# A change to a kernel

A Trainium2 kernel in raw Bass. Each change is traced through the code before it is run; then its result is given, and at the end why.

## The inputs

From the reference program:

~~~python
D_MODEL = 1024
BATCH = 1
SEQ = 1024
DEPTH = 2
GRID_W = 64
CTX_LEN = 256
HEAD_DIM = 64
EPS = 1e-6
A_HEADS = 8
A_KV_HEADS = 2
A_GROUP = A_HEADS // A_KV_HEADS
A_Q = A_HEADS * HEAD_DIM
A_KV = A_KV_HEADS * HEAD_DIM
A_IN = A_Q + 2 * A_KV
Q_BLOCK = 128
ROPE_THETA = 10000.0
ROPE_FREQS = HEAD_DIM // 4
B_GROUPS = 8
B_CH = 64
B_WIDTH = B_GROUPS * B_CH
CHUNK = 128
C_HEADS = 8
C_W = C_HEADS * HEAD_DIM
NA_MAX_ROWS = 8
NA_COLS = 16
D_CH = 512
CONV_W = 31
MIX_WIDTH = A_Q + B_WIDTH
EVEN_IN = A_IN + 2 * B_WIDTH
ODD_IN = 3 * C_W + 2 * D_CH
N_EVEN = (DEPTH + 1) // 2
N_ODD = DEPTH // 2
N_EXPERTS = 16
N_GROUPS = 4
EXPERTS_PER_GROUP = N_EXPERTS // N_GROUPS
TOPK_GROUPS = 1
TOP_K = 2
D_EXPERT = 512
MOE_BLOCK = 256
kernel_name = 'hybrid_flow_backbone'
~~~

The reference program's inputs, by name, type and shape:

~~~text
x: float32 [1, 1024, 1024]
c: float32 [1, 1024]
ctx: float32 [1, 256, 1024]
c_ctx: float32 [1024]
router_w: float32 [1024, 16]
router_b: float32 [16]
ada_w: float32 [2, 1024, 6144]
ada_b: float32 [2, 6144]
norm1_g: float32 [2, 1024]
norm2_g: float32 [2, 1024]
ev_w_in: float32 [1, 1024, 1792]
ev_w_out: float32 [1, 1024, 1024]
a_q_norm: float32 [1, 64]
a_k_norm: float32 [1, 64]
b_v_norm: float32 [1, 512]
b_ws: float32 [1, 8, 128, 128]
b_bs: float32 [1, 8, 128]
od_w_in: float32 [1, 1024, 2560]
od_w_out: float32 [1, 1024, 1024]
c_q_norm: float32 [1, 64]
c_k_norm: float32 [1, 64]
c_rpb: float32 [1, 8, 15, 31]
d_dw: float32 [1, 31, 512]
d_dw_b: float32 [1, 512]
d_ln_g: float32 [1, 512]
d_ln_b: float32 [1, 512]
moe_w_gate: float32 [2, 16, 1024, 512]
moe_w_up: float32 [2, 16, 1024, 512]
moe_w_down: float32 [2, 16, 512, 1024]
~~~

## The kernel

This version passes the check below. Parts that the changes do not touch are left out, as marked.

~~~python
from contextlib import ExitStack
import numpy as np
import concourse.bass as bass
from concourse import mybir
F32 = mybir.dt.float32
F32R = mybir.dt.float32r
I32 = mybir.dt.int32
ALU = mybir.AluOpType
ACT = mybir.ActivationFunctionType
AX = mybir.AxisListType
P = 128
D = 1024
KD = D // P
SEQ, CTX = 1024, 256
LT, CT = SEQ // P, CTX // P
NT = LT + CT
HD = 64
GRID_W = 64
# ... lines 19 to 25 left out
NE, NGRP, EPG = 16, 4, 4
# ... lines 27 to 36 left out
def bc(ap, dim, n):
    v = ap.unsqueeze(dim)
    shape = list(v.shape)
    shape[dim] = n
    return v.to_broadcast(shape)
# ... lines 42 to 48 left out
class Phase:
    def __init__(self, nc, name):
        self.nc, self.name, self.ctx, self.sems = nc, name, ExitStack(), []
# ... lines 52 to 59 left out
    def sb(self, name, shape, dt=F32):
        return self.ctx.enter_context(self.nc.sbuf_tensor(f"{self.name}_{name}", shape, dt))
    def alias(self, name, other, shape, dt=F32):
        at = self.nc.lookup_mloc(other).addr
        return self.nc.alloc_sbuf_tensor_at(f"{self.name}_{name}", shape, dt, offset=at)
    def ps(self, name, shape, dt=F32):
        return self.ctx.enter_context(self.nc.psum_tensor(f"{self.name}_{name}", shape, dt))
    def sem(self, name):
        self.sems.append(self.nc.alloc_semaphore(f"{self.name}_{name}"))
        return self.sems[-1]
# ... lines 70 to 95 stand in the diff
                          ).then_inc(self.w_in[u % self.RING], 16)
    def product(self, pe, s):
        for i in range(KD):
            u = s * KD + i
            pe.wait_ge(self.w_in[u % self.RING], 16 * (u // self.RING + 1))
            for n in range(4):
                mm = self.nc.tensor.matmul(self.acc[s][self.group(n), :], self.k.sT[:, i, :], self.w[u % self.RING][:, n * 512:(n + 1) * 512],
                                           start=(i == 0), stop=(i == KD - 1))
            mm.then_inc(self.w_used, 1)
    def add_bias(self, dve, s):
        if s == 0:
            dve.wait_ge(self.b_in, 64)
        dve.wait_ge(self.w_used, KD * (s + 1))
        for n in range(4):
            self.nc.vector.tensor_tensor(self.row[self.group(n), s, :], self.acc[s][self.group(n), :], self.bias[self.group(n), s, :],
                                         ALU.add).then_inc(self.row_ready, 1)
# ... lines 112 to 121 stand in the diff
        cT = ph.sb("cT", [P, KD, 2])
        c_in, silu_done = ph.sem("c_in"), ph.sem("silu_done")
        with nc.Block() as block:
            @block.sync
            def _(sp):
                for v, src in enumerate((c[0, :], c_ctx)):
                    sp.dma_start(cT[:, :, v], src.rearrange("(k p) -> p k", p=P),
                                 allow_slow_non_contiguous=True).then_inc(c_in, 16)
                part.load(sp)
            @block.scalar
            def _(act):
                part.load_bias(act)
                act.wait_ge(c_in, 32)
                nc.scalar.activation(k.sT[:, :, :], cT[:, :, :], ACT.Silu).then_inc(silu_done, 1)
                for i in range(len(weights.pieces) + 1):
                    if i < len(weights.pieces):
                        weights.load(act, i, i + 1)
                    if i:
# ... lines 140 to 157 stand in the diff
                    part.add_bias(dve, s)
class NormStage:
    def __init__(self, ph, k, l, tiles, src_of, two_streams):
# ... lines 161 to 189 left out
    def load(self, sp, i):
        if i >= 2:
            sp.wait_ge(self.pt_full, 2 * (i - 1))
        sp.dma_start(self.x[i % 2][:, :], self.src_of(self.tiles[i])).then_inc(self.x_in[i % 2], 16)
# ... lines 194 to 252 left out
    def product(self, out, i, w_hi, w_lo, cols):
        a, b = cols
        hi, lo = self.hi[i % 2], self.lo[i % 2]
        for c in range(KD):
            for n, (l, r) in enumerate(((hi, w_hi), (hi, w_lo), (lo, w_hi))):
                mm = self.nc.tensor.matmul(out, l[:, c, :], r[:, c, a:b], start=(c == 0 and n == 0),
                                           stop=(c == KD - 1 and n == 2))
        return mm
# ... lines 261 to 271 left out
    def __init__(self, ph, name, chunks, cols, src_of, raw=None, ring=2):
        self.RAW = ring
        self.nc, self.cols, self.src_of = ph.nc, cols, src_of
        self.half = cols // 2
# ... lines 276 to 281 left out
    def load(self, sp, a=0, b=None):
        for i, (c, h) in list(enumerate(self.pieces))[a:b]:
            if i >= self.RAW:
                sp.wait_ge(self.lo_done, i - self.RAW + 1)
            sp.dma_start(self.raw[i % self.RAW][:, :], self.src_of(c)[:, h * self.half:(h + 1) * self.half]
                         ).then_inc(self.raw_in[i % self.RAW], 16)
# ... lines 288 to 302 left out
def project_even(nc, k, w, q_norm, k_norm, v_norm, ws, bs, rope):
    with Phase(nc, "pe") as ph:
# ... lines 305 to 322 left out
        kT_hi = ph.sb("kT_hi", [P, 2, P], F32R)
# ... lines 324 to 334 left out
        S = {x: ph.sem(x) for x in (
            "small_in bs_in rope_ready ws_ready gemm_q gemm_kv gemm_u gemm_v sq_q stat_q rqk_done qn_done v_copied "
            "r1_done r2_done q_ready k_ready q_out0 q_out1 kT_full kT_hi kT_done u_done vz_done sqv_done statv_done rv_done "
            "vn_done mix_full m_ready m_out0 m_out1 chain_v chain_p").split()}
# ... lines 339 to 341 left out
        with nc.Block() as block:
            @block.sync
            def _(sp):
                ns.load_columns(sp)
                for i in range(NT):
                    ns.load(sp, i)
                for p in range(2):
                    sp.wait_ge(q_out[p], 16 * (NT // 2))
                    sp.wait_ge(m_out[p], 16 * (NT // 2))
# ... lines 351 to 377 left out
                        nc.scalar.activation(k.v0[:, tiles[j], :], ps_kv[:, 128:256], ACT.Copy).then_inc(S["v_copied"], 1)
# ... lines 379 to 512 left out
            def _(pe):
# ... lines 514 to 536 left out
                for j in range(NT):
# ... lines 538 to 550 left out
                    ns.product(ps_kv[:, 0:256], j, w.hi, w.lo, (512, 768)).then_inc(S["gemm_kv"], 1)
# ... lines 552 to 554 left out
                    ns.product(ps_u[:, :], j, w.hi, w.lo, (768, 1280)).then_inc(S["gemm_u"], 1)
                    if j:
                        pe.wait_ge(S["vz_done"], j)
                    ns.product(ps_v[:, :], j, w.hi, w.lo, (1280, 1792)).then_inc(S["gemm_v"], 1)
# ... lines 559 to 565 stand in the diff
    NQ = SEQ // QT
    with Phase(nc, "pc") as ph:
# ... lines 568 to 571 left out
        acc = [ph.sb(f"acc{q}", [P, CC, QT]) for q in range(NQ)]
# ... lines 573 to 583 left out
        S = {x: ph.sem('conv_' + x) for x in (
# ... lines 585 to 590 stand in the diff
            @block.sync
            def _(sp):
# ... lines 593 to 598 stand in the diff
                    sp.wait_ge(S["silu_done"], CC * (q + 1))
                    sp.dma_start(k.mT_d.rearrange("(c p) t -> p c t", p=P)[:, :, q * QT:(q + 1) * QT], acc[q][:, :, :]
                                 ).then_inc(S["stored"], 16)
                sp.wait_ge(S["stored"], 16 * NQ)
            @block.scalar
            def _(act):
                act.dma_start(taps_in[:, :], dw).then_inc(S["taps_in"], 16)
# ... lines 606 to 646 left out
                for q in range(NQ):
# ... lines 648 to 650 left out
# ... lines 651 to 657 stand in the diff
                ns.root(pool, 0)
                for i in range(LT):
# ... lines 660 to 662 left out
                    if i < PC:
# ... lines 664 to 669 stand in the diff
                EARLY = 6
                def convolve(q, a, b):
                    dve.wait_ge(S["yT_done"], min(4 * q + 5, LT))
                    for t in range(a, b):
                        for c in DVE_CHUNKS:
                            src = yT[:, c, q * QT + t:q * QT + t + QT]
# ... lines 676 to 728 left out
            def _(pe):
# ... lines 730 to 764 left out
                for q in range(NQ):
# ... lines 766 to 777 left out
                    total(ps_mu[:, :], acc[q], "mu_full")
                    pe.wait_ge(S["squared"], q + 1)
# ... lines 780 to 796 stand in the diff
        sq = ph.sb("sq", [P, 2 * BW])
        stat, r = ph.sb("stat", [P, 2 * H]), ph.sb("r", [P, 2 * H])
# ... lines 799 to 805 stand in the diff
            return 16 * (5 * (j // 2 + 1) if j < LT else 5 * (LT // 2) + 3)
        def first(j):
# ... lines 808 to 810 left out
        with nc.Block() as block:
            @block.sync
            def _(sp):
                ns.load_columns(sp)
                ns.load(sp, 0)
# ... lines 816 to 829 stand in the diff
# ... lines 830 to 834 left out
                    if i:
# ... lines 836 to 844 left out
                        if j >= 2:
                            act.wait_ge(head_out[j % 2], stored(j - 2))
                        nc.scalar.activation(v[j % 2][:, :], ps_v[:, :], ACT.Copy).then_inc(S["v_copied"], 1)
                        act.wait_ge(S["kT_full"], i)
                        nc.scalar.activation(k_hi[j % 2][:, :, :], ps_kT[:, :].rearrange("p (c t) -> p c t", c=4), ACT.Copy
                                             ).then_inc(S["kT_hi"], 1)
                        if j < LT:
# ... lines 852 to 890 stand in the diff
# ... lines 891 to 894 left out
                    if i:
# ... lines 896 to 900 left out
                        nc.gpsimd.tensor_tensor(r[:, h0:], stat[:, h0:], bc(k.mhalf[:, 0], 1, 2 * H - h0), ALU.pow
                                                ).then_inc(S["r_done"], 1)
                        pool.wait_ge(S["qk_done"], i)
# ... lines 904 to 918 stand in the diff
# ... lines 919 to 997 left out
        self.steps, self.first, self.last = [], {}, {}
# ... lines 999 to 1005 left out
        nt = len(self.tiles)
        for what in self.prepare(0):
# ... lines 1008 to 1021 left out
        for _, what in self.finish(nt - 1):
# ... lines 1023 to 1033 left out
    def finish(self, i):
        return [(1, ('normal', i)), (3, ('mixed', i)), (5, ('out', i, 0)), (8, ('out', i, 1)), (11, ('square', i)), (12, ('mean', i)),
                (13, ('norm', i)), (16, ('h', i, 0)), (16, ('h', i, 1)), (18, ('router', i))]
# ... lines 1037 to 1044 left out
    def event(self, what, *a):
        if what in ('q', 'max', 'shift', 'mixed', 'h'):
            b = self.next_bank
            self.banks[(what, *a)] = (b, self.uses[b])
            self.uses[b] += 1
            self.next_bank = 1 - b
        if what == 'drain':
            self.drains[a] = len(self.drains)
        self.events.append((what, *a))
def attend_even(nc, k, w_out):
    plan = EvenPlan()
    tiles, steps, nt = plan.tiles, plan.steps, len(plan.tiles)
# ... lines 1057 to 1068 left out
        gain, sums, total, aT = ph.sb("gain", [P, D]), ph.sb("sums", [P, 512]), ph.sb("total", [P, 512]), ph.sb("aT", [P, 512])
# ... lines 1070 to 1078 left out
        zero = ph.sb("zero", [P, D])
# ... lines 1080 to 1083 left out
        S = {n: ph.sem(n) for n in (
            "q_in m_in x_in rows_in rows_ready rw_in rw_hi_done rw_ready ones_ready copied scored exp_done valued drained q_hi q_lo max_done "
            "nmx_zero nmx_done shifted summed aT_ready a_hi a_lo m_hi g_full tmp_ready x_added x_stored sq_done ms_done rstd_done "
            "n_scaled h_ready h_stored h_hi router_full router_done zero_ready zeroed").split()}
# ... lines 1088 to 1420 left out
class OddPlan:
    def __init__(self):
        self.units = [(h, g) for h in range(8) for g in range(2)]
        self.steps, self.first, self.last = [], {}, {}
# ... lines 1425 to 1440 left out
        for s in range(2):
            self.event('scores', s)
        nu = len(self.units)
        for u in range(nu):
            for s in range(self.first[u], self.last[u] + 1):
# ... lines 1446 to 1453 stand in the diff
                    self.event('weights', s // 4)
                if s + 2 < len(self.steps):
# ... lines 1456 to 1461 stand in the diff
                (0, kt, 0 if kt < 7 else 1, min(kt - 1, 2) if kt < 4 else 4) for kt in range(2 * g, 2 * g + 6)]
# ... lines 1463 to 1467 left out
    def event(self, what, *a):
        if what in ('max', 'shift'):
            b = self.next_bank
            self.banks[(what, *a)] = (b, self.uses[b])
            self.uses[b] += 1
            self.next_bank = 1 - b
        self.events.append((what, *a))
# ... lines 1475 to 1481 stand in the diff
        vo = [ph.sb(f"vo{p}", [P, NT, 2, HD]) for p in range(2)]
        edge = [ph.sb(f"edge{p}", [P, 2, 10 * GRID_W]) for p in range(2)]
        edgeT = [ph.sb(f"edgeT{p}", [P, 2, 10 * GRID_W]) for p in range(2)]
        inner = [ph.sb(f"inner{p}", [P, 10 * GRID_W + CT * P]) for p in range(2)]
        innerT = [ph.sb(f"innerT{p}", [P, 10 * GRID_W]) for p in range(2)]
        sb = [ph.sb(f"sb{i}", [P, 512]) for i in range(2)]
# ... lines 1488 to 1491 left out
        sums, total = ph.sb("sums", [P, 2, 512]), ph.sb("total", [P, 2, 512])
# ... lines 1493 to 1496 left out
        S = {n: ph.sem(n) for n in ("filled filled_pool nmx_done shifted scored added exp_done valued drained inverted a_ready a_hi a_lo").split()}
        head_in = [ph.sem(f"head_in{p}") for p in range(2)]
        t_full = [ph.sem(f"t_full{i}") for i in range(2)]
        t_read = [ph.sem(f"t_read{i}") for i in range(2)]
        def full(eng, what, *x):
            b, n = plan.banks[(what, *x)]
            eng.wait_ge(t_full[b], n + 1)
            return ps_t[b], t_read[b]
        def emptied(eng, what, *x):
            b, n = plan.banks[(what, *x)]
            eng.wait_ge(t_read[b], n + 1)
        def head_ready(eng, h):
            eng.wait_ge(head_in[h % 2], 16 * LOADS * (h // 2 + 1))
# ... lines 1510 to 1519 stand in the diff
                        sp.wait_ge(S["valued"], plan.last[2 * (h - 2) + 1] + 1)
# ... lines 1521 to 1538 stand in the diff
                    act.dma_start(vo[h][:, :, h, :], k.v_d.rearrange("(t p) (h d) -> h p t d", p=P, d=HD)[h]).then_inc(head_in[h], 16)
# ... lines 1540 to 1576 left out
            def _(pool):
# ... lines 1578 to 1584 left out
                for ev in plan.events:
# ... lines 1586 to 1594 left out
                            load_w(i + w.RAW)
# ... lines 1596 to 1602 stand in the diff
                        nc.gpsimd.tensor_tensor(a[:, :], total[:, g, :], sums[:, g, :], ALU.mult).then_inc(S["a_ready"], 1)
                        pool.wait_ge(S["a_hi"], n)
                        c = slice(g * 512, (g + 1) * 512)
                        nc.gpsimd.tensor_tensor(k.a_lo[:, h // 2, c], a[:, :], as_f32(k.a_hi[:, h // 2, c]), ALU.subtract).then_inc(S["a_lo"], 1)
            @block.vector
            def _(dve):
                for p in range(2):
                    nc.vector.memset(as_f32(k1[p][HD:HD + 1, :]), 1.0).then_inc(S["filled"], 1)
# ... lines 1611 to 1623 left out
                for ev in plan.events:
# ... lines 1625 to 1649 left out
                    elif what == 'scores':
# ... lines 1651 to 1659 left out
                            dve.wait_ge(S["exp_done"], before + 1)
# ... lines 1661 to 1670 stand in the diff
# ... lines 1671 to 1740 left out
        S = {n: ph.sem(n) for n in (
            "rows_in rows_ready rw_in rw_hi_done rw_ready m_hi m_lo g_full tmp_ready x_added sq_done ms_done rstd_done n_scaled h_ready "
            "h_full h_hi h_lo router_full router_done").split()}
# ... lines 1744 to 1747 left out
                def load(i):
                    p = i % 2
                    if i >= 2:
                        sp.wait_ge(S["m_lo"], i - 1)
                        sp.wait_ge(x_out[p], 16 * (i // 2))
                        sp.wait_ge(S["n_scaled"], i - 1)
                    sp.dma_start(m[p][:, :, :], k.mT_d.rearrange("(c p) t -> p c t", p=P)[:, :, i * P:(i + 1) * P]).then_inc(m_in[p], 16)
                    sp.dma_start(x[p][:, :], k.stream_mid(i)).then_inc(x_in[p], 16)
# ... lines 1756 to 1901 left out
    def __init__(self, ph, w_gate, w_up, w_down):
        self.gate, self.up, self.down = w_gate, w_up, w_down
        self.gu = [ph.sb(f"gu{p}", [P, KD, 2 * F]) for p in range(2)]
        self.d = ph.sb("d", [P, KF, D])
        self.gu_in, self.d_in = [ph.sem(f"gu_in{p}") for p in range(2)], ph.sem("d_in")
# ... lines 1907 to 1913 left out
def route(nc, k, l, nt, raw, lower, count, token, ada_w, ada_b):
    with Phase(nc, f"ro{l}") as ph:
        aff, sel = ph.sb("aff", [P, nt, NE]), ph.sb("sel", [P, nt, NE])
        bias = ph.sb("bias", [P, NE])
# ... lines 1918 to 1921 left out
        zero = ph.sb("zero", [P, max_blocks(nt) + 1], I32)
# ... lines 1923 to 1929 left out
        before = ph.sb("before", [P, nt, NE])
# ... lines 1931 to 1937 left out
        consts_in, bias_in, aff_done, chain_v = ph.sem("consts_in"), ph.sem("bias_in"), ph.sem("aff_done"), ph.sem("chain_v")
# ... lines 1939 to 1945 stand in the diff
                sp.dma_start(bias[:, :], k.router_b.partition_broadcast(P)).then_inc(consts_in, 16)
# ... lines 1947 to 1950 left out
                if part:
                    part.load(sp)
# ... lines 1953 to 1959 stand in the diff
            @block.scalar
            def _(act):
                nc.scalar.activation(aff[:, :, :], k.logits[:, 0:nt, :], ACT.Sigmoid).then_inc(aff_done, 1)
                if part:
                    part.load_bias(act)
            @block.vector
            def _(dve):
# ... lines 1967 to 2025 left out
                step(tt(before[:, :, :], before[:, :, :], bc(cum[1][:, :], 1, nt), ALU.add))
                for j in range(2):
                    step(tt(cand[:, :, :], before[:, :, :], one[j][:, :, :], ALU.mult))
# ... lines 2029 to 2035 stand in the diff
                pe.wait_ge(both_ready, 1)
                pe.wait_ge(ones_ready, 1)
                b = both[:, :, :].rearrange("p t e -> p (t e)")
# ... lines 2039 to 2045 stand in the diff
                nc.gpsimd.memset(ones[:, :], 1.0).then_inc(ones_ready, 1)
                nc.gpsimd.memset(zero[:, :], 0).then_inc(zero_ready, 1)
                pool.wait_ge(zero_ready, 1)
                pool.dma_start(k.slot_d[l].rearrange("(p c) o -> p (c o)", p=P), zero[:, :]).then_inc(zeroed, 16)
# ... lines 2050 to 2056 left out
def experts(nc, k, l, raw, nt):
    most = max_blocks(nt)
    with Phase(nc, f"ex{l}") as ph:
# ... lines 2060 to 2063 left out
        at, nil = (ph.sb(x, [P, 1], I32) for x in ("at", "nil"))
# ... lines 2065 to 2073 left out
        S = {n: ph.sem(n) for n in "slots_in slots_float slots_full slots_ready at_ready x_in g_full gu_full silu_done h_ready h_full h_hi h_lo x_hi gu_hi_done gu_ready d_hi_done d_ready y_out".split()}
# ... lines 2075 to 2101 left out
        with nc.Block() as block:
# ... lines 2103 to 2163 left out
                def store(n):
                    for i in range(2):
                        act.wait_ge(y_read[i], n + 2)
                    act.dma_start(k.y_d.rearrange("(b p) d -> b p d", p=P)[bass.ds(within(n, most - 1), 1)].rearrange("b p d -> (b p) d"),
                                  y[:, :]).then_inc(S["y_out"], 16)
# ... lines 2169 to 2262 left out
            def _(pe):
# ... lines 2264 to 2272 left out
                def product(out, a_hi, a_lo, b_hi, b_lo, chunks, cols):
                    for c in range(chunks):
                        for j, (a, b) in enumerate(((a_hi, b_hi), (a_hi, b_lo), (a_lo, b_hi))):
                            mm = nc.tensor.matmul(out, a[:, c, :], b[:, c, cols], start=(c == 0 and j == 0),
                                                  stop=(c == chunks - 1 and j == 2))
                    return mm
# ... lines 2279 to 2313 left out
                def keep(e, p, n):
# ... lines 2315 to 2321 stand in the diff
        gate = ph.sb("gate", [P, nv, D])
        x = [ph.sb(f"x{p}", [P, D]) for p in range(2)]
        y = [[ph.sb(f"y{j}{p}", [P, D]) for p in range(2)] for j in range(2)]
        gate_in, chain_v = ph.sem("gate_in"), ph.sem("chain_v")
        x_in = [ph.sem(f"x_in{p}") for p in range(2)]
# ... lines 2327 to 2337 stand in the diff
                            sp.wait_ge(out[i % 2], 16 * (i // 2))
                        sp.dma_start(x[i % 2][:, :], k.x_d[i * P:(i + 1) * P, :]).then_inc(x_in[i % 2], 16)
                    if i:
                        j = i - 1
                        if j < nt:
# ... lines 2343 to 2358 stand in the diff
                    for j in range(2):
                        if i >= 2:
                            pool.wait_ge(done, i - 1)
                        pool.indirect_dma_start(y[j][i % 2][:, :], None, k.y_d,
                                                bass.IndirectOffsetOnAxis(k.dest[:, j, i:i + 1], 0)).then_inc(y_in[j][i % 2], 16)
            @block.vector
            def _(dve):
                step = chain(dve, chain_v)
                dve.wait_ge(gate_in, 16 * nv)
                for i in range(nt):
# ... lines 2369 to 2375 left out
                    dve.wait_ge(x_in[p], 16 * (i // 2 + 1))
# ... lines 2377 to 2382 stand in the diff
        'moe_w_gate', 'moe_w_up', 'moe_w_down']
# ... lines 2384 to 2395 left out
    skew = []
    for query, key in ((col, col + x - (P // 2 - 1)), (col + x - (P // 2 - 1), col)):
        first = np.clip(query - 8, 0, GRID_W - 16)
# ... lines 2399 to 2404 left out
def build(nc, t, out, stop=None):
    k = Kit()
    k.norm1_g, k.norm2_g, k.router_w, k.router_b = t['norm1_g'], t['norm2_g'], t['router_w'], t['router_b']
    def dram(name, shape, dt=F32):
        return nc.dram_tensor(name, shape, dt).ap()
# ... lines 2410 to 2416 left out
    k.spare_d = dram("spare_d", [1, D])
    k.slot_d = [dram(f"slot_d{l}", [(max_blocks(n) + 1) * P, 1], I32) for l, n in enumerate((NT, LT))]
    k.kh_d, k.kl_d = dram("kh_d", [BW, NT * P]), dram("kl_d", [BW, NT * P])
# ... lines 2420 to 2425 stand in the diff
    def stream_mid(tile):
        return k.x_d[tile * P:(tile + 1) * P, :]
    k.stream_in, k.stream_mid = stream_in, stream_mid
    with ExitStack() as ctx:
# ... lines 2430 to 2436 left out
            def _(sp):
                sp.dma_start(k.ident[:, :], t['k_ident']).then_inc(const_in, 16)
                sp.wait_ge(const_in, 16)
            @block.gpsimd
            def _(pool):
                nc.gpsimd.memset(k.mhalf[:, :], -0.5)
# ... lines 2443 to 2457 left out
        with ExitStack() as keep:
# ... lines 2459 to 2471 stand in the diff
            w = SplitWeights(ph, "w", KD, D, lambda i: t['od_w_out'][0][i * P:(i + 1) * P, :])
# ... lines 2473 to 2494 left out
~~~

## The check

Each version is built for the chip and then run in the instruction-level simulator with its race detector on. The run must end, and the outputs must be finite and agree with the reference within bounds. A version can fail by a data race, a semaphore race, a deadlock, NaN or inf, wrong values, a read of memory that it has not written, or a refusal by the build. The simulator fills memory that was never written with NaN and refuses most reads of bytes that still belong to an earlier tile.

## Change 1, to the kernel above

~~~diff
--- before.py
+++ after.py
@@ -70,26 +70,28 @@
 def as_f32(ap):
     return ap.bitcast(F32)
 class ModulationPart:
-    SETS, COLS = 3, 2 * D
-    def __init__(self, ph, k, l, ada_w, ada_b, ring):
+    COLS = 2 * D
+    def __init__(self, ph, k, l, ada_w, ada_b, ring, sets=(0, 1, 2)):
         nc = ph.nc
+        self.sets, self.units = sets, len(sets) * KD
         self.nc, self.k, self.l, self.ada_w, self.ada_b, self.RING = nc, k, l, ada_w, ada_b, ring
         self.w = [ph.sb(f"mod_w{i}", [P, self.COLS]) for i in range(ring)]
-        self.bias = ph.sb("mod_bias", [P, self.SETS, 512])
-        self.row = ph.sb("mod_row", [P, self.SETS, 512])
-        self.acc = [ph.ps(f"mod_acc{s}", [P, 512]) for s in range(self.SETS)]
+        self.bias = ph.sb("mod_bias", [P, len(sets), 512])
+        self.row = ph.sb("mod_row", [P, len(sets), 512])
+        self.acc = [ph.ps(f"mod_acc{s}", [P, 512]) for s in sets]
         self.b_in = ph.sem("mod_b_in")
         self.w_in = [ph.sem(f"mod_w_in{i}") for i in range(ring)]
         self.w_used, self.row_ready, self.stored = ph.sem("mod_w_used"), ph.sem("mod_row_ready"), ph.sem("mod_stored")
     def group(self, n):
         return slice(32 * n, 32 * n + 2)
     def load_bias(self, eng):
-        b = self.ada_b[self.l, :].rearrange("(s n c) -> n s c", s=self.SETS, n=4)
+        a, b = self.sets[0] * self.COLS, (self.sets[-1] + 1) * self.COLS
+        rows = self.ada_b[self.l, a:b].rearrange("(s n c) -> n s c", s=len(self.sets), n=4)
         for n in range(4):
-            eng.dma_start(self.bias[self.group(n), :, :], b[n].partition_broadcast(2)).then_inc(self.b_in, 16)
-    def load(self, eng):
-        for u in range(self.SETS * KD):
-            s, i = divmod(u, KD)
+            eng.dma_start(self.bias[self.group(n), :, :], rows[n].partition_broadcast(2)).then_inc(self.b_in, 16)
+    def load(self, eng, a=0, b=None):
+        for u in range(a, self.units if b is None else b):
+            s, i = self.sets[u // KD], u % KD
             if u >= self.RING:
                 eng.wait_ge(self.w_used, u - self.RING + 1)
             eng.dma_start(self.w[u % self.RING][:, :], self.ada_w[self.l, i * P:(i + 1) * P, s * self.COLS:(s + 1) * self.COLS]
@@ -112,10 +114,10 @@
     def store(self, eng, s):
         for n in range(4):
             eng.wait_ge(self.row_ready, 4 * s + n + 1)
-            c = s * self.COLS + n * 512
+            c = self.sets[s] * self.COLS + n * 512
             eng.dma_start(self.k.mod_d[self.l, :, c:c + 512], self.row[self.group(n), s, :]).then_inc(self.stored, 16)
     def finish(self, eng):
-        eng.wait_ge(self.stored, 16 * 4 * self.SETS)
+        eng.wait_ge(self.stored, 16 * 4 * len(self.sets))
 def modulation(nc, k, c, c_ctx, ada_w, ada_b, weights):
     with Phase(nc, "mod") as ph:
         part = ModulationPart(ph, k, 0, ada_w, ada_b, 4)
@@ -140,18 +142,18 @@
                         weights.round_hi(act, i - 1, i)
             @block.gpsimd
             def _(pool):
-                for s in range(part.SETS):
+                for s in range(len(part.sets)):
                     part.store(pool, s)
                 part.finish(pool)
             @block.tensor
             def _(pe):
                 pe.wait_ge(silu_done, 1)
-                for s in range(part.SETS):
+                for s in range(len(part.sets)):
                     part.product(pe, s)
             @block.vector
             def _(dve):
                 piece = 0
-                for s in range(part.SETS):
+                for s in range(len(part.sets)):
                     while piece < min(len(weights.pieces), 6 * (s + 1)):
                         weights.rest_lo(dve, piece, piece + 1)
                         piece += 1
@@ -559,7 +561,7 @@
                 finish(NT - 1)
 def conv_weights(ph, w_in):
     return SplitWeights(ph, "w", KD, 2 * BW, lambda i: w_in[i * P:(i + 1) * P, 3 * BW:5 * BW])
-def project_conv(nc, k, w, dw, dw_b, ln_g, ln_b):
+def project_conv(nc, k, w, dw, dw_b, ln_g, ln_b, rpbs, skews):
     CC = BW // P
     QT = 4 * P
     PC = 2
@@ -585,6 +587,11 @@
             "diag_ready eps_ready prod_full prod_done taps_in taps_full taps_ready cols_in mean_ready zero_ready gemm_a gemm_g sg_done y_ready yT_full yT_done conv_done "
             "mu_full centred squared var_full var_ready root_done normed silu_done stored").split()}
         ns.tile_used = S["gemm_g"]
+        PART = 8
+        bias_rows = [ph.sb(f"bias_rows{o}", [8 * 15, P]) for o in range(2)]
+        skew = [ph.sb(f"skew{i}", [8 * 15, PART, P]) for i in range(2)]
+        rows = [ph.sb(f"rows{i}", [8 * 15, PART, P]) for i in range(2)]
+        R = {x: ph.sem('rows_' + x) for x in ("zero", "bias_in", "skew_in0", "skew_in1", "made", "out0", "out1")}
         DVE_CHUNKS = list(range(PC, CC))
         ND = len(DVE_CHUNKS)
         with nc.Block() as block:
@@ -593,6 +600,9 @@
                 ns.load_columns(sp)
                 ns.load(sp, 0)
                 ns.load(sp, 1)
+                sp.wait_ge(R["zero"], 2)
+                for o in range(2):
+                    sp.dma_start(bias_rows[o][:, P // 2 - 16:P // 2 + 15], rpbs[o].rearrange("h r c -> (h r) c")).then_inc(R["bias_in"], 16)
                 for i in range(2, LT):
                     ns.load(sp, i)
                 for q in range(NQ):
@@ -651,7 +661,27 @@
                     silu(q)
             @block.gpsimd
             def _(pool):
+                def load_skew(n):
+                    o, part = divmod(n, GRID_W // PART)
+                    pool.dma_start(skew[n % 2][:, :, :].rearrange("p c x -> p (c x)"),
+                                   skews[o, part * PART * P:(part + 1) * PART * P].partition_broadcast(8 * 15)).then_inc(R[f"skew_in{n % 2}"], 16)
+                def mask_rows(n):
+                    o, part = divmod(n, GRID_W // PART)
+                    pool.wait_ge(R[f"skew_in{n % 2}"], 16 * (n // 2 + 1))
+                    if n >= 2:
+                        pool.wait_ge(R[f"out{n % 2}"], 16 * (n // 2))
+                    nc.gpsimd.tensor_tensor(rows[n % 2][:, :, :], skew[n % 2][:, :, :], bc(bias_rows[o][:, :], 1, PART), ALU.add
+                                            ).then_inc(R["made"], 1)
+                    pool.wait_ge(R["made"], n + 1)
+                    pool.dma_start(k.rows_d[o].rearrange("h r c x -> (h r) c x")[:, part * PART:(part + 1) * PART, :], rows[n % 2][:, :, :]
+                                   ).then_inc(R[f"out{n % 2}"], 16)
+                    if n + 2 < 2 * GRID_W // PART:
+                        load_skew(n + 2)
                 nc.gpsimd.memset(mean_w[:, :], 1.0 / BW).then_inc(S["mean_ready"], 1)
+                for o in range(2):
+                    nc.gpsimd.memset(bias_rows[o][:, :], 0.0).then_inc(R["zero"], 1)
+                for n in range(2):
+                    load_skew(n)
                 nc.gpsimd.memset(eps[:, :], EPS).then_inc(S["eps_ready"], 1)
                 for a in (0, HALO + SEQ):
                     nc.gpsimd.memset(yT[:, :, a:a + HALO], 0.0).then_inc(S["zero_ready"], 1)
@@ -664,6 +694,11 @@
                         pool.wait_ge(S["taps_ready"], 1)
                         nc.gpsimd.tensor_tensor(diag[i][:, :, :], bc(k.ident[:, :], 1, CONV), bc(taps[:, i, :], 2, P), ALU.mult
                                                 ).then_inc(S["diag_ready"], 1)
+                pool.wait_ge(R["bias_in"], 32)
+                for n in range(2 * GRID_W // PART):
+                    mask_rows(n)
+                for p in range(2):
+                    pool.wait_ge(R[f"out{p}"], 16 * GRID_W // PART)
             @block.vector
             def _(dve):
                 step_count = [0]
@@ -780,17 +815,13 @@
                     if q:
                         pe.wait_ge(S["var_ready"], q)
                     total(ps_var[:, :], sq, "var_full")
-def project_odd(nc, k, w_in, q_norm, k_norm, rpbs, skews):
+def project_odd(nc, k, w_in, q_norm, k_norm):
     H = BW // HD
     with Phase(nc, "po") as ph:
         w = SplitWeights(ph, "w", KD, 3 * BW, lambda i: w_in[i * P:(i + 1) * P, 0:3 * BW])
         tiles = list(range(NT))
         ns = NormStage(ph, k, 1, tiles, k.stream_mid, True)
         gains = ph.sb("gains", [P, 2, HD])
-        bias_rows = [ph.sb(f"bias_rows{o}", [8 * 15, P]) for o in range(2)]
-        PART = 8
-        skew = [ph.sb(f"skew{i}", [8 * 15, PART, P]) for i in range(2)]
-        rows = [ph.sb(f"rows{i}", [8 * 15, PART, P]) for i in range(2)]
         q_hi, k_hi = ([ph.sb(f"{n}{i}", [P, 4, P], F32R) for i in range(2)] for n in ("q_hi", "k_hi"))
         q_lo, k_lo = ([ph.sb(f"{n}{i}", [P, 4, P], F32R) for i in range(2)] for n in ("q_lo", "k_lo"))
         v = [ph.sb(f"v{i}", [P, BW]) for i in range(2)]
@@ -799,7 +830,7 @@
         qk = ph.sb("qk", [P, 2 * BW])
         ps_q, ps_k, ps_v, ps_kT, ps_qT = (ph.ps(f"ps_{x}", [P, BW]) for x in ("q", "k", "v", "kT", "qT"))
         S = {x: ph.sem('head_' + x) for x in ("gains_in gemm_q gemm_k gemm_v sq_done sums_done stat_done r_done qk_done q_ready k_ready "
-                                    "v_copied rows_zero rows_in skew_in rows_made rows_out kT_full kT_hi kT_done qT_full qT_hi qT_done").split()}
+                                    "v_copied tables_out kT_full kT_hi kT_done qT_full qT_hi qT_done").split()}
         ns.tile_used = S["gemm_v"]
         head_out = [ph.sem(f"head_out{i}") for i in range(2)]
         def stored(j):
@@ -816,14 +847,33 @@
                 ns.load(sp, 1)
                 for n, src in enumerate((q_norm, k_norm)):
                     sp.dma_start(gains[:, n, :], src.partition_broadcast(P)).then_inc(S["gains_in"], 16)
-                sp.wait_ge(S["rows_zero"], 2)
-                for o in range(2):
-                    sp.dma_start(bias_rows[o][:, P // 2 - 16:P // 2 + 15], rpbs[o].rearrange("h r c -> (h r) c")).then_inc(S["rows_in"], 16)
+                def tables(h):
+                    for o in range(2):
+                        for half in range(2):
+                            s = slice(half * GRID_W, (half + 1) * GRID_W)
+                            for dst, r0, n in ((k.inner_d[o, h, s, :], (3, 4)[o], 8), (k.edge_d[o, h, s, 0, :], (5, 1)[o] - half, 10),
+                                               (k.edge_d[o, h, s, 1, :], (1, 5)[o] - half, 10)):
+                                ap = bass.AP(k.rows_d.tensor, ((o * 8 + h) * 15 + r0) * GRID_W * P + P // 2 - 1,
+                                             [[P - 1, GRID_W], [GRID_W * P, n], [1, GRID_W]])
+                                sp.dma_start(dst.rearrange("p (s c) -> p s c", s=n), ap).then_inc(S["tables_out"], 16)
                 w.load(sp)
                 for i in range(2, NT):
                     ns.load(sp, i)
+                    tables(i - 2)
+                sp.wait_ge(S["tables_out"], 16 * 12 * 8)
             @block.scalar
             def _(act):
+                def store_heads(j):
+                    p, t = j % 2, slice(j * P, (j + 1) * P)
+                    act.wait_ge(S["kT_done"], j + 1)
+                    parts = [(k.kh_d, k_hi), (k.kl_d, k_lo)]
+                    if j < LT:
+                        act.wait_ge(S["qT_done"], j + 1)
+                        parts += [(k.qh_d, q_hi), (k.ql_d, q_lo)]
+                    for dst, src in parts:
+                        act.dma_start(dst[:, t].rearrange("(c p) t -> p c t", p=P), as_f32(src[p][:, :, :])).then_inc(head_out[p], 16)
+                    act.wait_ge(S["v_copied"], j + 1)
+                    act.dma_start(k.v_d[t, :], v[p][:, :]).then_inc(head_out[p], 16)
                 ns.square(act, 0)
                 for i in range(NT + 1):
                     if i < NT:
@@ -852,39 +902,13 @@
                             act.wait_ge(S["qT_full"], i)
                             nc.scalar.activation(q_hi[j % 2][:, :, :], ps_qT[:, :].rearrange("p (c t) -> p c t", c=4), ACT.Copy,
                                                  scale=HD ** -0.5).then_inc(S["qT_hi"], 1)
+                        if j:
+                            store_heads(j - 1)
+                store_heads(NT - 1)
+                for p in range(2):
+                    act.wait_ge(head_out[p], stored(NT - 2 + p))
             @block.gpsimd
             def _(pool):
-                def store_heads(j):
-                    p, t = j % 2, slice(j * P, (j + 1) * P)
-                    pool.wait_ge(S["kT_done"], j + 1)
-                    parts = [(k.kh_d, k_hi), (k.kl_d, k_lo)]
-                    if j < LT:
-                        pool.wait_ge(S["qT_done"], j + 1)
-                        parts += [(k.qh_d, q_hi), (k.ql_d, q_lo)]
-                    for dst, src in parts:
-                        pool.dma_start(dst[:, t].rearrange("(c p) t -> p c t", p=P), as_f32(src[p][:, :, :])).then_inc(head_out[p], 16)
-                    pool.wait_ge(S["v_copied"], j + 1)
-                    pool.dma_start(k.v_d[t, :], v[p][:, :]).then_inc(head_out[p], 16)
-                def load_skew(n):
-                    o, part = divmod(n, GRID_W // PART)
-                    pool.dma_start(skew[n % 2][:, :, :].rearrange("p c x -> p (c x)"),
-                                   skews[o, part * PART * P:(part + 1) * PART * P].partition_broadcast(8 * 15)).then_inc(S["skew_in"], 16)
-                def mask_rows(n):
-                    o, part = divmod(n, GRID_W // PART)
-                    pool.wait_ge(S["rows_in"], 32)
-                    pool.wait_ge(S["skew_in"], 16 * (n + 1))
-                    if n >= 2:
-                        pool.wait_ge(S["rows_out"], 16 * (n - 1))
-                    nc.gpsimd.tensor_tensor(rows[n % 2][:, :, :], skew[n % 2][:, :, :], bc(bias_rows[o][:, :], 1, PART), ALU.add
-                                            ).then_inc(S["rows_made"], 1)
-                    pool.wait_ge(S["rows_made"], n + 1)
-                    pool.dma_start(k.rows_d[o].rearrange("h r c x -> (h r) c x")[:, part * PART:(part + 1) * PART, :], rows[n % 2][:, :, :]
-                                   ).then_inc(S["rows_out"], 16)
-                    if n + 1 < 2 * GRID_W // PART:
-                        load_skew(n + 1)
-                for o in range(2):
-                    nc.gpsimd.memset(bias_rows[o][:, :], 0.0).then_inc(S["rows_zero"], 1)
-                load_skew(0)
                 ns.root(pool, 0)
                 pool.wait_ge(S["gains_in"], 32)
                 for i in range(NT + 1):
@@ -904,15 +928,6 @@
                         if j < LT:
                             nc.gpsimd.tensor_tensor(per_head(qk[:, 0:BW]), per_head(qk[:, 0:BW]), bc(gains[:, 0, :], 1, H),
                                                     ALU.mult).then_inc(S["q_ready"], 1)
-                        if j:
-                            store_heads(j - 1)
-                            for n in (2 * j - 2, 2 * j - 1):
-                                if n < 2 * GRID_W // PART:
-                                    mask_rows(n)
-                store_heads(NT - 1)
-                pool.wait_ge(S["rows_out"], 16 * 2 * GRID_W // PART)
-                for p in range(2):
-                    pool.wait_ge(head_out[p], stored(NT - 2 + p))
             @block.vector
             def _(dve):
                 ns.prepare_columns(dve)
@@ -1446,8 +1461,11 @@
                 at = s - self.first[u]
                 if u + 1 < nu and at < 4:
                     self.event('max', u + 1, at)
-                if at == 2 and u and self.units[u - 1][0] % 2:
-                    self.event('normal', u - 1)
+                if u and self.units[u - 1][0] % 2:
+                    if 2 <= at < 6:
+                        self.event('invert', u - 1, at - 2)
+                    if at == 6:
+                        self.event('normal', u - 1)
                 if u + 1 < nu and at == 6:
                     self.event('shift', u + 1)
                 if s % 4 == 3 and s // 4 < 16:
@@ -1456,6 +1474,8 @@
                     self.event('scores', s + 2)
                 self.event('values', s)
             self.event('drain', u)
+        for c in range(4):
+            self.event('invert', nu - 1, c)
         self.event('normal', nu - 1)
     def local(self, g):
         return [(0, kt, max(kt - 2, 0) if kt > 3 else 0, min(kt + 3, 4)) if g == 0 else
@@ -1475,7 +1495,7 @@
 def attend_odd(nc, k, w):
     plan = OddPlan()
     units, steps = plan.units, plan.steps
-    LOADS = 19
+    LOADS = 13
     with Phase(nc, "at1") as ph:
         kb, k1 = ([ph.sb(f"{n}{p}", [P, NT * P], F32R) for p in range(2)] for n in ("kb", "k1"))
         qb, qr = ([ph.sb(f"{n}{p}", [P, SEQ], F32R) for p in range(2)] for n in ("qb", "qr"))
@@ -1510,10 +1530,12 @@
         with nc.Block() as block:
             @block.sync
             def _(sp):
-                def rows(dst, o, h, r0, n):
-                    ap = bass.AP(k.rows_d.tensor, ((o * 8 + h) * 15 + r0) * GRID_W * P + P // 2 - 1,
-                                 [[P - 1, GRID_W], [GRID_W * P, n], [1, GRID_W]])
-                    sp.dma_start(dst.rearrange("p (s c) -> p s c", s=n), ap).then_inc(head_in[h % 2], 16)
+                def tables(h, o, edges, inners, first):
+                    p = h % 2
+                    for half in range(2):
+                        s, a = slice(half * GRID_W, (half + 1) * GRID_W), (first + half) * GRID_W
+                        sp.dma_start(inners[p][s, a:a + 8 * GRID_W], k.inner_d[o, h, s, :]).then_inc(head_in[p], 16)
+                    sp.dma_start(edges[p][:, :, :], k.edge_d[o, h]).then_inc(head_in[p], 16)
                 for h in range(8):
                     p = h % 2
                     if h >= 2:
@@ -1521,18 +1543,10 @@
                     r = slice(h * HD, (h + 1) * HD)
                     for dst, src in ((qb[p][0:HD, :], k.qh_d), (qb[p][HD:P, :], k.qh_d), (kb[p][0:HD, :], k.kh_d), (kb[p][HD:P, :], k.kl_d)):
                         sp.dma_start(as_f32(dst), src[r, :]).then_inc(head_in[p], 16)
-                    for half in range(2):
-                        s = slice(half * GRID_W, (half + 1) * GRID_W)
-                        rows(inner[p][s, half * GRID_W:(half + 8) * GRID_W], 0, h, 3, 8)
-                        for g, r0 in enumerate((5, 1)):
-                            rows(edge[p][s, g, :], 0, h, r0 - half, 10)
+                    tables(h, 0, edge, inner, 0)
                     sp.dma_start(as_f32(qr[p][0:HD, :]), k.ql_d[r, :]).then_inc(head_in[p], 16)
                     sp.dma_start(as_f32(k1[p][0:HD, :]), k.kh_d[r, :]).then_inc(head_in[p], 16)
-                    for half in range(2):
-                        s = slice(half * GRID_W, (half + 1) * GRID_W)
-                        rows(innerT[p][s, (half + 1) * GRID_W:(half + 9) * GRID_W], 1, h, 4, 8)
-                        for g, r0 in enumerate((1, 5)):
-                            rows(edgeT[p][s, g, :], 1, h, r0 - half, 10)
+                    tables(h, 1, edgeT, innerT, 1)
             @block.scalar
             def _(act):
                 for h in range(2):
@@ -1596,7 +1610,7 @@
                     elif what == 'normal':
                         h, g = units[i]
                         n = h // 2 * 2 + g + 1
-                        pool.wait_ge(S["inverted"], n)
+                        pool.wait_ge(S["inverted"], 4 * n)
                         if n > 1:
                             pool.wait_ge(S["a_lo"], n - 1)
                             pool.wait_ge(S["a_hi"], n - 1)
@@ -1661,10 +1675,10 @@
                         dve.wait_ge(S["scored"], s + 1)
                         nc.vector.tensor_tensor(sb[(m - 1) % 2][:, 0:n], ps_s[s % 2][:, 0:n], tab[:, slot * GRID_W:slot * GRID_W + n], ALU.add
                                                 ).then_inc(S["added"], 1)
-                    elif what == 'normal':
-                        h, g = units[i]
+                    elif what == 'invert':
+                        (h, g), c = units[i], slice(ev[2] * P, (ev[2] + 1) * P)
                         dve.wait_ge(S["drained"], i + 1)
-                        nc.vector.reciprocal(sums[:, g, :], sums[:, g, :]).then_inc(S["inverted"], 1)
+                        nc.vector.reciprocal(sums[:, g, c], sums[:, g, c]).then_inc(S["inverted"], 1)
             @block.tensor
             def _(pe):
                 def bank(what, *x):
@@ -1939,7 +1953,7 @@
         both_ready, sums_full, dest_ready = ph.sem("both_ready"), ph.sem("sums_full"), ph.sem("dest_ready")
         zero_ready, zeroed, scattered = ph.sem("zero_ready"), ph.sem("zeroed"), ph.sem("scattered")
         ones_ready = ph.sem("ones_ready")
-        part = ModulationPart(ph, k, 1, ada_w, ada_b, 8) if l == 0 else None
+        part = ModulationPart(ph, k, 1, ada_w, ada_b, 8, (0,)) if l == 0 else None
         with nc.Block() as block:
             @block.sync
             def _(sp):
@@ -1953,7 +1967,7 @@
                 raw.load_d(sp, 0)
                 raw.load_gu(sp, 1, 1)
                 if part:
-                    for s in range(part.SETS):
+                    for s in range(len(part.sets)):
                         part.store(sp, s)
                     part.finish(sp)
                 sp.wait_ge(consts_in, 64)
@@ -2029,7 +2043,7 @@
                     step(red(dest[:, j], cand[:, :, :], AX.X, ALU.add))
                 nc.vector.tensor_copy(k.dest[:, :, 0:nt], dest[:, :, :]).then_inc(dest_ready, 1)
                 if part:
-                    for s in range(part.SETS):
+                    for s in range(len(part.sets)):
                         part.add_bias(dve, s)
             @block.tensor
             def _(pe):
@@ -2039,7 +2053,7 @@
                 nc.tensor.matmul(ps_before[:, :], low[:, :], b, start=True, stop=True)
                 nc.tensor.matmul(ps_total[:, :], ones[:, :], b, start=True, stop=True).then_inc(sums_full, 1)
                 if part:
-                    for s in range(part.SETS):
+                    for s in range(len(part.sets)):
                         part.product(pe, s)
             @block.gpsimd
             def _(pool):
@@ -2315,7 +2329,7 @@
                     total[0] = one(e, p, n)
                 for_experts(pe, keep)
                 lower(total[0] - 1, NE - 1)
-def combine(nc, k, l, nt, w=None):
+def combine(nc, k, l, nt, w=None, ada=None):
     last = nt == LT
     with Phase(nc, f"co{l}") as ph:
         nv = 1 if last else 2
@@ -2327,11 +2341,13 @@
         y_in = [[ph.sem(f"y_in{j}{p}") for p in range(2)] for j in range(2)]
         out = [ph.sem(f"out{p}") for p in range(2)]
         done = ph.sem("done")
+        part = ModulationPart(ph, k, 1, *ada, 6, (1, 2)) if ada else None
         with nc.Block() as block:
             @block.sync
             def _(sp):
                 for v in range(nv):
                     sp.dma_start(gate[:, v, :], k.mod_d[l, v, G2 * D:(G2 + 1) * D].partition_broadcast(P)).then_inc(gate_in, 16)
+                placed = 0
                 for i in range(nt + 2):
                     if i < nt:
                         if i >= 2:
@@ -2343,16 +2359,31 @@
                             sp.wait_ge(done, j + 1)
                             dst = k.out[0, j * P:(j + 1) * P, :] if last else k.x_d[j * P:(j + 1) * P, :]
                             sp.dma_start(dst, x[j % 2][:, :]).then_inc(out[j % 2], 16)
+                    if part:
+                        some = 2 * (i + 1) if i < nt else part.units
+                        part.load(sp, placed, min(some, part.units))
+                        placed = min(some, part.units)
                 for p in range(2):
                     sp.wait_ge(out[p], 16 * (nt // 2))
             @block.scalar
             def _(act):
+                if part:
+                    part.load_bias(act)
                 if w is not None:
                     for i in range(len(w.pieces)):
                         w.load(act, i, i + 1)
                         if i:
                             w.round_hi(act, i - 1, i)
                     w.round_hi(act, len(w.pieces) - 1)
+                if part:
+                    for s in range(len(part.sets)):
+                        part.store(act, s)
+                    part.finish(act)
+            @block.tensor
+            def _(pe):
+                if part:
+                    for s in range(len(part.sets)):
+                        part.product(pe, s)
             @block.gpsimd
             def _(pool):
                 for i in range(nt):
@@ -2377,6 +2408,9 @@
                     nc.vector.tensor_tensor(x[p][:, :], x[p][:, :], b, ALU.add).then_inc(done, 1)
                     if w is not None and 2 * i < len(w.pieces):
                         w.rest_lo(dve, 2 * i, 2 * i + 2)
+                if part:
+                    for s in range(len(part.sets)):
+                        part.add_bias(dve, s)
 _INS = ['x', 'c', 'ctx', 'c_ctx', 'router_w', 'router_b', 'ada_w', 'ada_b', 'norm1_g', 'norm2_g',
         'ev_w_in', 'ev_w_out', 'a_q_norm', 'a_k_norm', 'b_v_norm', 'b_ws', 'b_bs',
         'od_w_in', 'od_w_out', 'c_q_norm', 'c_k_norm', 'c_rpb', 'd_dw', 'd_dw_b', 'd_ln_g', 'd_ln_b',
@@ -2420,6 +2454,7 @@
     k.qh_d, k.ql_d = dram("qh_d", [BW, SEQ]), dram("ql_d", [BW, SEQ])
     k.v_d = dram("v_d", [NT * P, BW])
     k.rows_d = dram("rows_d", [2, 8, 15, GRID_W, P])
+    k.edge_d, k.inner_d = dram("edge_d", [2, 8, P, 2, 10 * GRID_W]), dram("inner_d", [2, 8, P, 8 * GRID_W])
     k.out = out
     def stream_in(tile):
         return t['x'][0, tile * P:(tile + 1) * P, :] if tile < LT else t['ctx'][0, (tile - LT) * P:(tile - LT + 1) * P, :]
@@ -2459,13 +2494,14 @@
             moe(nc, k, keep, 0, t, NT)
             with Phase(nc, "cw") as ph:
                 w = conv_weights(ph, t['od_w_in'][0])
-                combine(nc, k, 0, NT, w)
+                combine(nc, k, 0, NT, w, (t['ada_w'], t['ada_b']))
                 if stop == 'moe0':
                     return k
-                project_conv(nc, k, w, t['d_dw'][0], t['d_dw_b'][0], t['d_ln_g'][0], t['d_ln_b'][0])
+                project_conv(nc, k, w, t['d_dw'][0], t['d_dw_b'][0], t['d_ln_g'][0], t['d_ln_b'][0],
+                             (t['c_rpb'][0], t['k_rpb_back'][0]), t['k_skew'])
         if stop == 'conv':
             return k
-        project_odd(nc, k, t['od_w_in'][0], t['c_q_norm'][0], t['c_k_norm'][0], (t['c_rpb'][0], t['k_rpb_back'][0]), t['k_skew'])
+        project_odd(nc, k, t['od_w_in'][0], t['c_q_norm'][0], t['c_k_norm'][0])
         if stop == 'po':
             return k
         with Phase(nc, "ow") as ph:
~~~

### Trace

1. The hunks in order.
- `ModulationPart` takes `sets`. `bias`, `row`, `acc`, the unit count and the `stored` total follow `len(sets)`, the column offsets follow the members of `sets`, and `load` gains a range.
- `modulation` loops use `len(part.sets)`.
- `project_conv` gains `bias_rows`, `skew`, `rows` and the semaphores `R`. SP loads `bias_rows`, and Pool builds `rows_d` there.
- `project_odd` loses that work. SP copies `rows_d` to `edge_d`/`inner_d`, and `store_heads` moves from Pool to Act.
- `OddPlan` splits the reciprocal into four `invert` events and moves `normal` from `at == 2` to `at == 6`.
- `attend_odd` loads ready tables; `LOADS` goes from 19 to 13.
- `route` computes layer-1 set 0 only; `combine` of layer 0 computes sets 1 and 2 with ring 6.
- `build` adds two DRAM tensors and new arguments.

2. Modulation indices. With `(1, 2)`, `units` = 16. `load_bias` takes columns 2048 to 6144, viewed as s=2, n=4, c=512, matching `bias[group(n), :, :]` of [2, 2, 512]. Unit 0 reads weight columns 2048:4096, and unit 15 reads set 2, row block 7. `product(pe, s)` and `acc[s]` use list positions 0 and 1, while `store` uses `self.sets[s] * self.COLS + n * 512`: 2048 first, 5632 last. `stored` receives 8 × 16 = 128, and `finish` waits for 16·4·2 = 128. In `route` with `(0,)`, 8 units fit ring 8 and `finish` waits for 64 from four stores. With the default, sets are 0, 1, 2 as before.

3. Can SP stall inside `combine`? At i=0 it places units 0 and 1; at i=3 it places 6 and 7, needing `w_used` ≥ 1 and 2; at i=7 it places 14 and 15, needing 9 and 10. From i=8 the range is (16, 16). PE waits only for `w_in[u % 6]`, so units 0 to 5 raise `w_used` to 6 without DVE. Slot 0 is reused at unit 6 after `mm.then_inc(self.w_used, 1)` of unit 0. The last of the four in-order matmuls carries that increment, and TensorE completes matmuls in program order. No cycle exists on this path.

4. Act and DVE in `combine`. Act runs `load_bias`, then the weight rounding, then `store`. DVE finishes its tile loop, whose `rest_lo` relies on Act's rounding, before `add_bias`. Act reaches its first `row_ready` wait only after all rounding, so neither blocks the other. `add_bias` waits `b_in` 64 and `w_used` 8, then 16. At 8 PE may be writing `acc[1]`, but each [128, 512] fp32 accumulator fills one bank, so DVE on `acc[0]` meets no PE write. PE writing PSUM and Vector reading it are legal.

5. Are the right columns available on time? Set 0 holds chunks 0 and 1 and is stored by `route` before layer 1 starts. Sets 1 and 2 land before `combine` ends through `part.finish(act)`. The printed read in that block is `k.mod_d[l, v, ...]` with l=0, while stores go to layer 1. The columns read by `load_columns` and the allocation of `k.sT` are left out. `k.sT` was already used by the layer-0 `route`.

6. `rows` in `project_conv`. Pool memsets both `bias_rows`; SP waits `R["zero"]` ≥ 2 and loads columns 48:79. Those memsets depend on nothing. Pool waits `bias_in` 32, both DMAs in full. For n=0, `skew_in0` ≥ 16; for n=2, `skew_in0` ≥ 32 and `out0` ≥ 16; for n=15, `skew_in1` ≥ 128 and `out1` ≥ 112. `load_skew(n + 2)` follows `pool.wait_ge(R["made"], n + 1)`, so the add has finished reading that slot. Each parity has its own load and store semaphore with only one DMA outstanding, which respects the Trainium skill's DMA warning (DMA: Bandwidth & Descriptors) about in-flight DMAs sharing a count. The end waits are 16·64//8 = 128, eight stores per parity. `rows_d` is therefore complete.

7. The `tables` copies. `i - 2` runs 0 to 7, twelve DMAs per head, 96 in all; 96·16 = 1536 equals the final wait, so shared completion order is harmless. Shapes: `inner_d[o, h, s, :]` is [64, 512] as [64, 8, 64]; an edge is [64, 640] as [64, 10, 64]. Start rows: o=0 edges 5−half and 1−half; o=1 edges 1−half and 5−half; inner 3 and 4, as in the removed code. Largest row is 5+9 = 14, and the largest offset inside it is 63 + 63·127 + 63 = 8127, below 8192. Both halves, both g and all heads are covered, so no hole is read later.

8. Could Act wait on itself in `store_heads`? At j=1 it stores tile 0; at j=9 it stores tile 8; tile 9 follows the loop. Act's wait `act.wait_ge(head_out[j % 2], stored(j - 2))` at j=2 needs tile 0, issued in Act's previous trip. `store_heads(j - 1)` needs `kT_done` ≥ j, after Act issued `kT_hi` for tile j−1 one trip earlier. Act has also passed `kT_full` ≥ i for tile j, and `ps_kT` is a single buffer, so its reader of tile j−1 must normally have finished. The DVE lines incrementing `kT_done` are left out. The same three conditions still precede the DMAs, including `v_copied` for Act's own copy. Final totals are 16·23 per parity: four tiles of five plus one of three.

9. The waits removed from Pool are `kT_done`, `qT_done`, `v_copied`, `rows_in`, `skew_in`, `rows_out`, `rows_made` and the final `head_out`. The row waits leave with their buffers; the others move to Act. Does Pool still need one to rewrite `r`? Its write at trip i+1 follows `pool.wait_ge(S["qk_done"], i)`, which marks the earlier consumer. Pool's multiply on `qk` sits after the same wait.

10. `invert`. Each unit has 8 steps, so `at` 2 to 6 exists. Unit (1, 0) yields four increments and Pool waits 4·1; the last unit (7, 1) has n=8 and waits 32. Four slices of 128 cover 512. DVE waits `drained` ≥ i+1 as before. The next drain into the same `sums[:, g]` is at the end of the unit two later, after `normal` in event order. The drain engine's guard lines are left out.

11. `LOADS`. Four q/k loads, three, two, three, and one `vo` load make 13; the old sum was 4+6+2+6+1 = 19. `inner` starts at half·64 and `innerT` at (half+1)·64, ending at 640, the tile's width. The written columns are unchanged.

12. Space. `combine` gains 48 KiB of ring plus 8 KiB; `project_conv` gains 17 KiB. What persists there is left out, so the total cannot be formed. This is the main open point.

13. No printed line produces a failure. The riskiest new access is Act's store of `k_hi`, `k_lo` and `v`; `act.wait_ge(S["kT_done"], j + 1)` and the `v_copied` wait close it. The forecast is a pass, with remaining doubt on SBUF space and on the unprinted guards.

Verdict before the run: it passes the check (chance of passing: 80 in 100).

### Result

The version passed the check. It also gave the right result on a Trainium2 chip.

## Why change 1 passed

A near version failed with a semaphore race:

~~~text
SemaphoreRace: Pool (I-10992) waits for semaphore $145 pc_rows_skew_in >= 16, which can be met by Pool (I-10943) (incremented it to 16) and also by Pool (I-10944) (incremented it to 32): on hardware the wait may pass after either.
~~~

From that version to this one:

~~~diff
--- before.py
+++ after.py
@@ -592,5 +592,5 @@
         skew = [ph.sb(f"skew{i}", [8 * 15, PART, P]) for i in range(2)]
         rows = [ph.sb(f"rows{i}", [8 * 15, PART, P]) for i in range(2)]
-        R = {x: ph.sem('rows_' + x) for x in ("zero", "bias_in", "skew_in", "made", "out")}
+        R = {x: ph.sem('rows_' + x) for x in ("zero", "bias_in", "skew_in0", "skew_in1", "made", "out0", "out1")}
         DVE_CHUNKS = list(range(PC, CC))
         ND = len(DVE_CHUNKS)
@@ -665,15 +665,15 @@
                     o, part = divmod(n, GRID_W // PART)
                     pool.dma_start(skew[n % 2][:, :, :].rearrange("p c x -> p (c x)"),
-                                   skews[o, part * PART * P:(part + 1) * PART * P].partition_broadcast(8 * 15)).then_inc(R["skew_in"], 16)
+                                   skews[o, part * PART * P:(part + 1) * PART * P].partition_broadcast(8 * 15)).then_inc(R[f"skew_in{n % 2}"], 16)
                 def mask_rows(n):
                     o, part = divmod(n, GRID_W // PART)
-                    pool.wait_ge(R["skew_in"], 16 * (n + 1))
+                    pool.wait_ge(R[f"skew_in{n % 2}"], 16 * (n // 2 + 1))
                     if n >= 2:
-                        pool.wait_ge(R["out"], 16 * (n - 1))
+                        pool.wait_ge(R[f"out{n % 2}"], 16 * (n // 2))
                     nc.gpsimd.tensor_tensor(rows[n % 2][:, :, :], skew[n % 2][:, :, :], bc(bias_rows[o][:, :], 1, PART), ALU.add
                                             ).then_inc(R["made"], 1)
                     pool.wait_ge(R["made"], n + 1)
                     pool.dma_start(k.rows_d[o].rearrange("h r c x -> (h r) c x")[:, part * PART:(part + 1) * PART, :], rows[n % 2][:, :, :]
-                                   ).then_inc(R["out"], 16)
+                                   ).then_inc(R[f"out{n % 2}"], 16)
                     if n + 2 < 2 * GRID_W // PART:
                         load_skew(n + 2)
@@ -698,5 +698,6 @@
                 for n in range(2 * GRID_W // PART):
                     mask_rows(n)
-                pool.wait_ge(R["out"], 16 * 2 * GRID_W // PART)
+                for p in range(2):
+                    pool.wait_ge(R[f"out{p}"], 16 * GRID_W // PART)
             @block.vector
             def _(dve):
~~~

The place most likely to break is the skew prefetch moved into `project_conv`. `for n in range(2): load_skew(n)` puts two loads in flight before any wait, and `load_skew(n + 2)` keeps the second slot loading while the first is consumed.

In the near version both loads incremented one `skew_in`, and `pool.wait_ge(R["skew_in"], 16 * (n + 1))` asked for 16 at n=0. The message says that the wait on `pc_rows_skew_in >= 16` can be met by I-10943 or I-10944; these are likely `load_skew(0)` and `load_skew(1)`. The rule is in the message and in the Trainium skill (DMA: Bandwidth & Descriptors): DMAs in flight together need one semaphore per slot where a wait counts only some of them.

Here `R[f"skew_in{n % 2}"]` with `16 * (n // 2 + 1)` leaves one load outstanding per semaphore, since load n+2 follows the wait for load n. `out0` and `out1` do the same for the stores.

The kernel before the change also shared one `skew_in`. It was protected there because only `load_skew(0)` came first and `load_skew(n + 1)` followed the wait for load n. Its single `rows_out` wait alone would let two stores be in flight, but each store was issued only after the `skew_in` wait for a load issued behind the previous store.

The trace in hindsight. The forecast was right. Step 6 decided it: it named one load and one store semaphore per parity with one DMA outstanding, and its counts (32 and 16 at n=2, 128 and 112 at n=15, 128 at the end) recount correctly. Step 5 (`load_columns`, `k.sT`), step 8 (`kT_done` increments), step 10 (the drain guards and the eight steps per unit, whose context part is not printed) and step 12 (the space total) rested on left-out lines. The build and the simulator pass settle the space doubt and show that the unprinted guards held in that run; the chip run gave the right result as well.

To carry over. When a change prefetches a second buffer slot, check whether two DMAs now in flight increment one semaphore that a wait reads at an intermediate count; if so, giving each slot its own semaphore and its own count cures it.
